# A change to a kernel

A Trainium2 kernel in raw Bass. Each change is traced through the code before it is run; then its result is given, and at the end why.

## The inputs

From the reference program:

~~~python
D_MODEL = 1024
BATCH = 1
SEQ = 256
DEPTH = 2
POOL_WINDOWS = (2, 4, 8, 16)
N_POOL_GROUPS = 4
POOL_GROUP_DIM = 64
POOL_WIDTH = N_POOL_GROUPS * POOL_GROUP_DIM
DIFF_HEADS = 6
DIFF_HEAD_DIM = 64
DIFF_V_DIM = 2 * DIFF_HEAD_DIM
DIFF_QK = 2 * DIFF_HEADS * DIFF_HEAD_DIM
DIFF_WIDTH = DIFF_HEADS * DIFF_V_DIM
DIFF_QBLOCK = 128
CONV_CH = 256
CONV_WIDTH = 31
MOBA_HEADS = 6
MOBA_HEAD_DIM = 128
MOBA_WIDTH = MOBA_HEADS * MOBA_HEAD_DIM
MOBA_BLOCK = 256
MOBA_TOPK = 3
MOBA_QCHUNK = 16
MIX_WIDTH = POOL_WIDTH + DIFF_WIDTH
AB_IN = POOL_WIDTH + 2 * DIFF_QK + DIFF_WIDTH
CD_IN = 2 * CONV_CH + 3 * MOBA_WIDTH
D_FF = -(-8 * D_MODEL // (3 * 256)) * 256
N_AB = (DEPTH + 1) // 2
N_CD = DEPTH // 2
EPS = 1e-6
NEG = -1e30
kernel_name = "hybrid_pool_diffattn_conformer_moba_trunk"
_drawn_inputs = setup_inputs
def setup_inputs(seed: int = 0) -> dict:
    key = jax.random.key(seed)
    ks = jax.random.split(key, 20)
    f32 = jnp.float32
    def nrm(k, shape, s):
        return jax.random.normal(k, shape, f32) * s
    return {
        "x": nrm(ks[0], (BATCH, SEQ, D_MODEL), 1.0),
        "norm_mix_g": 1.0 + nrm(ks[1], (DEPTH, D_MODEL), 0.02),
        "norm_ffn_g": 1.0 + nrm(ks[2], (DEPTH, D_MODEL), 0.02),
        "norm_final_g": 1.0 + nrm(ks[3], (D_MODEL,), 0.02),
        "ab_w_in": nrm(ks[4], (N_AB, D_MODEL, AB_IN), D_MODEL ** -0.5),
        "ab_w_out": nrm(ks[5], (N_AB, MIX_WIDTH, D_MODEL), MIX_WIDTH ** -0.5),
        "pool_w": nrm(ks[6], (N_AB, N_POOL_GROUPS, POOL_GROUP_DIM, POOL_GROUP_DIM), POOL_GROUP_DIM ** -0.5),
        "pool_scale": 1.0 + nrm(ks[7], (N_AB, POOL_WIDTH), 0.02),
        "diff_lambda": nrm(ks[8], (N_AB, 4, DIFF_HEAD_DIM), 0.1),
        "diff_subln_g": 1.0 + nrm(ks[9], (N_AB, DIFF_V_DIM), 0.02),
        "cd_w_in": nrm(ks[10], (N_CD, D_MODEL, CD_IN), D_MODEL ** -0.5),
        "cd_w_out": nrm(ks[11], (N_CD, MIX_WIDTH, D_MODEL), MIX_WIDTH ** -0.5),
        "conv_w": nrm(ks[12], (N_CD, CONV_WIDTH, CONV_CH), CONV_WIDTH ** -0.5),
        "conv_b": nrm(ks[13], (N_CD, CONV_CH), 0.02),
        "conv_ln_g": 1.0 + nrm(ks[14], (N_CD, CONV_CH), 0.02),
        "conv_ln_b": nrm(ks[15], (N_CD, CONV_CH), 0.02),
        "ffn_w_gate": nrm(ks[16], (DEPTH, D_MODEL, D_FF), D_MODEL ** -0.5),
        "ffn_w_up": nrm(ks[17], (DEPTH, D_MODEL, D_FF), D_MODEL ** -0.5),
        "ffn_w_down": nrm(ks[18], (DEPTH, D_FF, D_MODEL), D_FF ** -0.5),
    }
def setup_inputs(seed=0):
    import zlib
    import numpy as np
    out = dict(_drawn_inputs(seed))
    spreads = {}
    factors = {'norm_ffn_g': 3.253,
     'norm_final_g': 3.013,
     'pool_scale': 7.182,
     'diff_subln_g': 3.933,
     'conv_b': 5.781,
     'conv_ln_g': 8.0,
     'conv_ln_b': 8.0}
    for name, (base, spread) in spreads.items():
        noise = np.random.default_rng([zlib.crc32(name.encode()), seed]).standard_normal(out[name].shape)
        drawn = base * np.exp(spread * noise) if base else spread * noise
        out[name] = __import__('jax').numpy.asarray(drawn.astype(out[name].dtype))
    for name, factor in factors.items():
        out[name] = (out[name] * factor).astype(out[name].dtype)
    return out
~~~

## The kernel

This version passes the check below. Parts that the changes do not touch are left out, as marked.

~~~python
import math
from contextlib import ExitStack
import concourse.bass as bass
from concourse import mybir
F32 = mybir.dt.float32
F32R = mybir.dt.float32r
BF16 = mybir.dt.bfloat16
ALU = mybir.AluOpType
ACT = mybir.ActivationFunctionType
AX_X = mybir.AxisListType.X
P = 128
HALVES = 2
# ... lines 13 to 23 left out
FIRST_PARTS = 3
RAW_SLOTS = 3
SLOTS = 6
LOADS = 2
# ... lines 28 to 34 stand in the diff
def half_of_acts(l, i):
    return (i + sum(i - 2 >= a for a in SEVEN_AT[l])) % 2
def places():
    loads, preps, place = [], [], {}
# ... lines 39 to 54 left out
    for l in range(2):
# ... lines 56 to 61 left out
        for i in range(NCH):
            if i in SEVEN_AT[l]:
# ... lines 64 to 69 left out
                down = load(("down", l, i - 1), SPARE)
# ... lines 71 to 102 left out
def trunk(nc, x, x_cols, norm_mix_g, norm_ffn_g, norm_final_g, params_in, slabs, out):
    SEQ, D = x.shape
    KC = D // P
# ... lines 106 to 122 left out
    def up_slab(l, i):
        return place["up", l, i, 0]
    def down_slab(l, i):
        return place["down", l, i]
    def seven_no(l, i):
        return len(SEVEN_AT[0]) * l + SEVEN_AT[l].index(i)
    def in_seven(l, i):
        return i in SEVEN_AT[l] or i - 1 in SEVEN_AT[l]
    ctx = ExitStack()
    with ctx:
        def sb(name, shape, dt=F32):
            return ctx.enter_context(nc.sbuf_tensor(name, shape, dt))
        def sem(name):
            return ctx.enter_context(nc.semaphore(name))
# ... lines 137 to 179 left out
        forms = spare[:, :].rearrange("p (h k t) -> p h k t", h=HALVES, k=KC)
        bank = ctx.enter_context(nc.psum_tensor("bank", [P, 8, 512], F32))
# ... lines 182 to 196 left out
        xT_hi, xT_lo = (xT[:, :, s, :, :].rearrange("p k n t -> p n k t") for s in range(2))
# ... lines 198 to 226 left out
        gain_loaded = sem("gain_loaded")
        params_loaded = sem("params_loaded")
        out_stored = sem("out_stored")
        raw_loaded = [sem(f"raw_loaded{i}") for i in range(RAW_SLOTS + 1)]
        block_sum = sem("block_sum")
        low_copied = sem("low_copied")
        x_kept = sem("x_kept")
        forms_made = sem("forms_made")
        forms_hi_ready = sem("forms_hi_ready")
        forms_ready = sem("forms_ready")
        seven_copied = sem("seven_copied")
        seven_added = sem("seven_added")
        half_loaded = [sem(f"half_loaded{i}") for i in range(PARTED - FIRST_SLABS)]
# ... lines 240 to 242 left out
        slab_used = sem("slab_used")
# ... lines 244 to 257 left out
        xt_lo = sem("xt_lo")
# ... lines 259 to 291 left out
        up_done = sem("up_done")
# ... lines 293 to 308 left out
        def norm_no(st, half=0, b=0):
            return 4 * (st - 1) + 2 * half + b
# ... lines 311 to 332 left out
        def _(sp):
            def load(n):
                key, r, free = loads[n]
                for what, count in free or ():
                    sp.wait_ge({"lo": lo_ready, "forms": forms_ready, "sum": block_sum}[what], count)
# ... lines 338 to 342 left out
            def load_first(s):
# ... lines 344 to 352 left out
                if s == 0:
                    sp.dma_start(x_rest[:, 4:KC, :], cols_of[:, 4:KC, :]).then_inc(cols_loaded[3], 16)
            def load_gain(st):
                g = [norm_ffn_g[0:1, :], norm_mix_g[1:2, :], norm_ffn_g[1:2, :], norm_final_g][st - 1]
                if st > 1:
                    sp.wait_ge(normed, norm_no(st))
# ... lines 359 to 369 left out
            def load_x():
                sp.wait_ge(cols_lo, KC)
# ... lines 372 to 379 left out
            for b in range(2):
                c = slice(b * HALFD, (b + 1) * HALFD)
                sp.wait_ge((normed, last_scaled)[b], (norm_no(4) + 1, 1)[b])
                sp.dma_start(out[0:P, c], h[:, 0, c]).then_inc(out_stored, 16)
            sp.wait_ge(normed, norm_no(4) + 2)
            sp.dma_start(out[P:2 * P, 3 * D // 4:], h[:, 1, 3 * D // 4:]).then_inc(out_stored, 16)
            sp.wait_ge(normed, norm_no(4) + 3)
# ... lines 387 to 390 left out
        def _(pool):
# ... lines 392 to 405 left out
            pool.wait_ge(cols_lo, KC)
# ... lines 407 to 423 left out
        def _(act):
            A = nc.scalar.activation
            def split_hi(s):
                r, made = preps[s]
                if FIRST_SLABS <= s < PARTED:
                    part_his(s)
                act.wait_ge(raw_loaded[r], made)
                if s >= SLOTS:
                    act.wait_ge(slab_used, s - SLOTS + 1)
                c = slice((FIRST_PARTS * 512 if s < FIRST_SLABS else SLAB // 2) if s < PARTED else 0, SLAB)
                A(w_hi[:, s % SLOTS, c], raw_of(r, c), ACT.Copy).then_inc(hi_ready, 1)
# ... lines 435 to 465 left out
            def norm_hi(st, half, blocks=(0, 1)):
                for b in blocks:
                    act.wait_ge(normed_t, norm_no(st, half, b) + 1)
                    A(xT_hi[:, half, 4 * b:4 * b + 4, :], bank[:, 6 + b, :].rearrange("p (k t) -> p k t", k=4),
                      ACT.Copy).then_inc(xt_hi, 1)
            def q_evac(g, sub=0):
                if g == 0:
                    act.wait_ge(*((q_done, 1) if sub == 0 else (slab_used, mix0[0] + NAT[0] + 2)))
                    A(qT[:, sub, :], bank[:, Q_FIRST[sub], 0:SEQ], ACT.Copy).then_inc((q_half, q_copied)[sub], 1)
                    return
                act.wait_ge(q_done, g + 1)
                A(qT.rearrange("p s t -> p (s t)"), bank[:, QK_BANKS[g][0], :], ACT.Copy).then_inc(q_copied, 1)
# ... lines 478 to 493 left out
            def copy_tile(j, sub):
                if sub < 3:
                    act.wait_ge(tile_done, 3 * j + sub + 1)
                else:
                    act.wait_ge(slab_used, mix0[1] + NAT[1] + 2 * j + 2)
                if j and sub == 0:
                    act.wait_ge(scored, 3 + j)
                A((qT, kT)[sub // 2][:, sub % 2, :], bank[:, QK_PAIR_BANKS[sub % 2], 0:SEQ], ACT.Copy).then_inc(tile_copied, 1)
# ... lines 502 to 507 left out
            def probT_evac(l, j):
                g = 3 * l + j
                for hd in range(1 + l):
                    act.wait_ge(prob_t, 2 * g + hd + 1)
                    A(probT[:, hd, :, :].rearrange("p b q -> p (b q)"), bank[:, PROB_T_BANKS[j][hd], 0:3 * P],
                      ACT.Copy).then_inc(probT_a, 1)
# ... lines 514 to 519 left out
            def y_hi_evac(l, j):
                act.wait_ge(y_t, 3 * l + j + 1)
                A(yT_hi[:, :, 2 + 2 * j:4 + 2 * j, :],
                  bank[:, Y_BANK[l][j], :].rearrange("p (h k t) -> p h k t", h=2, k=2), ACT.Copy).then_inc(y_hi, 1)
            def mix0_act():
# ... lines 525 to 528 left out
                for half in range(HALVES):
                    act.wait_ge(pow_done, pow_no("norm", 0, half))
                    act.wait_ge(slab_used, 2)
                    A(v[:, half, 0:512], bank[:, 4 + half, :], ACT.Copy, scale=rstd[:, half:half + 1])\
                        .then_inc(nat_copied, 1)
                for half in range(HALVES):
                    act.wait_ge(slab_used, 4)
# ... lines 536 to 545 left out
                A(u_in[:, :, UPAD:], bank[:, 6, :].rearrange("p (c t) -> p c t", c=2), ACT.Copy).then_inc(branch_act, 1)
# ... lines 547 to 563 left out
                for c in range(2):
                    A(yT_hi[:, :, c, :], bank[:, POOL_BANK, c * 256:(c + 1) * 256].rearrange("p (h t) -> p h t", h=2),
                      ACT.Copy, scale=chan[:, c, TAPS + 3:TAPS + 4]).then_inc(branch_act, 1)
# ... lines 567 to 575 left out
            def mix1_act():
                m, o, f = mix0[1], out0[1], ffn0[1]
                def gate_tanh(half):
                    act.wait_ge(*((nat_done, 1) if half == 0 else (slab_used, m + 2)))
                    A(tmp_t[:, half, :], bank[:, 4, 256:512], ACT.Tanh, scale=0.5).then_inc(branch_act, 1)
                def v_evac(half):
                    act.wait_ge(*((nat_done, 2) if half == 0 else (slab_used, m + 4)))
                    A(v[:, half, 0:512], bank[:, 5, :], ACT.Copy).then_inc(nat_copied, 1)
                def last_v_evac(half):
                    act.wait_ge(*((nat_done, 3) if half == 0 else (slab_used, m + 5)))
                    A(v[:, half, 512:768], bank[:, 4 + half, 0:256], ACT.Copy).then_inc(nat_copied, 1)
# ... lines 587 to 636 left out
                A(yT_hi[:, :, 0:2, :].rearrange("p h c t -> p c h t"),
                  conv_acc.rearrange("p c (h t) -> p c h t", h=2), ACT.Copy, scale=0.5).then_inc(branch_act, 1)
# ... lines 639 to 645 left out
            def last_scale(half):
# ... lines 647 to 649 left out
                A(h[:, half, c], gained[:, 1 - half, :], ACT.Copy, scale=rstd[:, half:half + 1]).then_inc(last_scaled, 1)
            def ffn_act(l):
                U = 2 * NCH * l
                def silu(i, half, p):
                    if half == 0:
                        act.wait_ge(up_done, up_no(l, i))
                    else:
                        act.wait_ge(slab_used, up_slab(l, i) + 2)
                    A(tmp_t[:, p, :], bank[:, 4 + p, 0:256], ACT.Silu).then_inc(silu_done, 1)
                def at_hi_evac(n, p, ip, half):
                    act.wait_ge(act_t, turn_no(l, n))
                    A(actT_hi[:, half, 2 * ip:2 * ip + 2, :].rearrange("p k t -> p (k t)"),
                      bank[:, 6 + p, 0:256], ACT.Copy).then_inc(at_hi, 1)
                f = ffn0[l]
                norm_squares(2 * l + 1, 0)
                norm_hi(2 * l + 1, 0)
                split_his(f + 3)
                for b in range(2):
                    act.wait_ge(xt_lo, norm_no(2 * l + 1, 0, b) + 1)
                    A(forms[:, 0, 4 * b:4 * b + 4, :], bank[:, 6 + b, :].rearrange("p (k t) -> p k t", k=4),
                      ACT.Copy).then_inc(x_kept, 1)
                norm_squares(2 * l + 1, 1)
                silu(0, 0, 0)
                norm_hi(2 * l + 1, 1)
                split_his(f + 4)
                silu(1, 0, 1)
                at_hi_evac(0, 0, 0, 0)
                split_his(f + 5)
# ... lines 678 to 683 left out
                def pair_low(i, q):
                    act.wait_ge(slab_used, up_slab(l, i) + q + 1)
                    act.wait_ge(act_ready, U + 2 * i + q - 1)
                    b = 4 + 2 * q
                    A(gate_up[:, q, :, :], bank[:, b:b + 2, SEQ:2 * SEQ], ACT.Copy).then_inc(low_copied, 1)
# ... lines 689 to 691 left out
                def act_hi(n, q, ip):
                    act.wait_ge(act_ready, U + n + 1)
                    A(actT_hi[:, :, 2 * ip + q, :], act_sb[:, q, :].rearrange("p (h t) -> p h t", h=HALVES),
                      ACT.Copy).then_inc(at_hi, 1)
                def chunk(i, p):
                    s = up_slab(l, i) + 3
                    pair_low(i, 0)
                    split_hi(s)
                    gate_silu(2 * i, 0)
                    split_hi(s + 1)
                    if i == 2 and SEVEN_AT[l]:
                        forms_split()
                    act_hi(2 * i, 0, p)
                    pair_low(i, 1)
                    split_hi(s + 2)
                    gate_silu(2 * i + 1, 1)
                    act_hi(2 * i + 1, 1, p)
                def second_before_seven(i, p):
                    a = i + 2
                    pair_low(i, 0)
                    split_hi(up_slab(l, i + 1) + 1)
                    gate_silu(2 * i, 0)
                    split_hi(place["down", l, i])
                    act_hi(2 * i, 0, p)
                    if i == 2:
                        forms_split()
                    pair_low(i, 1)
                    split_hi(place["b11", l, a])
                    gate_silu(2 * i + 1, 1)
                    act_hi(2 * i + 1, 1, p)
                    split_sum_hi(l, a, "t1")
                def chunk_before_seven(i, p):
# ... lines 724 to 732 left out
                def forms_split():
                    act.wait_ge(forms_made, l + 1)
                    A(forms_hi[:, :, :, :], forms[:, :, :, :], ACT.Copy).then_inc(forms_hi_ready, 1)
                def seven_copy(a):
                    act.wait_ge(slab_used, place["b11", l, a] + 1)
                    act.wait_ge(act_ready, U + 2 * a - 1)
                    A(sum_a, bank[:, 4, :], ACT.Copy).then_inc(seven_copied, 1)
# ... lines 740 to 744 left out
                def seven_hi(a, j):
                    act.wait_ge(act_t, seven_turn_no(l, a, j))
                    half, ip = SEVEN_HALF[j], half_of_acts(l, a + SEVEN_CHUNK[j])
                    A(actT_hi[:, half, 2 * ip:2 * ip + 2, :].rearrange("p k t -> p (k t)"),
                      bank[:, SEVEN_TURN_BANK[j], 0:256], ACT.Copy).then_inc(at_hi, 1)
                def seven(a):
                    split_hi(place["down", l, a - 1])
                    seven_copy(a)
                    split_hi(place["b22", l, a])
                    split_hi(place["b21", l, a])
                    split_sum_hi(l, a, "t4")
                    seven_silu(a, 0)
                    split_hi(place["down", l, a + 1])
                    seven_silu(a, 1)
                    seven_hi(a, 0)
                    split_hi(up_slab(l, a + 2))
# ... lines 761 to 764 left out
                    split_hi(up_slab(l, a + 2) + 1)
                    seven_hi(a, 3)
                    split_hi(place["down", l, a])
                for i in range(2, NCH - 1):
                    if i + 1 in SEVEN_AT[l]:
                        chunk_before_seven(i, half_of_acts(l, i))
                    elif i + 2 in SEVEN_AT[l]:
                        if i == 2 or in_seven(l, i - 1):
                            split_hi(up_slab(l, i + 1))
                        second_before_seven(i, half_of_acts(l, i))
                    elif i in SEVEN_AT[l]:
                        seven(i)
                    elif not in_seven(l, i):
                        chunk(i, half_of_acts(l, i))
                        if i + 3 in SEVEN_AT[l]:
                            split_hi(up_slab(l, i + 2))
# ... lines 781 to 800 left out
            act.dma_start(first_cols, x_cols[:, 0:KC + SEQ]).then_inc(cols_loaded[0], 16)
# ... lines 802 to 816 left out
        def _(dve):
            V = nc.vector
            chain = [0]
            def link(ins):
                chain[0] += 1
                ins.then_inc(dve_chain, 1)
                dve.wait_ge(dve_chain, chain[0])
            def split_lo(s):
                if FIRST_SLABS <= s < PARTED:
                    part_los(s)
                dve.wait_ge(hi_ready, s + 1)
                c = slice((FIRST_PARTS * 512 if s < FIRST_SLABS else SLAB // 2) if s < PARTED else 0, SLAB)
                V.tensor_tensor(w_lo[:, s % SLOTS, c], raw_of(preps[s][0], c),
                                w_hi[:, s % SLOTS, c].bitcast(F32), ALU.subtract).then_inc(lo_ready, 1)
# ... lines 831 to 858 left out
            def norm_rows():
                for half in range(HALVES):
# ... lines 861 to 863 left out
                    V.tensor_scalar(meansq[:, half:half + 1], meansq[:, half:half + 1], sumsq[:, n + 1:n + 2],
                                    1.0 / D, ALU.add, ALU.mult).then_inc(pow_asked, 1)
# ... lines 866 to 870 left out
            def norm_add(st, half):
                for b in range(2):
                    if half and b:
                        dve.wait_ge(slab_used, (ffn0[0], mix0[1], ffn0[1], SLABS)[st - 1])
# ... lines 875 to 877 left out
                    V.tensor_tensor(hp, bank[:, 2 * half + b, :], hp, ALU.add).then_inc(h_added, 1)
# ... lines 879 to 904 left out
            def first_columns():
                dve.wait_ge(acc_done, 12)
                V.tensor_tensor(h[:, 1, 0:HALFD], bank[:, 2, :], h[:, 1, 0:HALFD], ALU.add).then_inc(h_added, 1)
            def last_columns():
                edge = slice(HALFD + 256, 2 * HALFD)
                dve.wait_ge(h_added, 15)
                dve.wait_ge(normed, norm_no(4) + 1)
                V.tensor_tensor(gained[:, 0, :], h[:, 1, 0:HALFD], gain[:, 0:HALFD], ALU.mult).then_inc(gain_used, 1)
                dve.wait_ge(squared, 19)
                V.tensor_scalar(meansq[:, 1:2], sumsq[:, 2:3], EPS, None, ALU.add).then_inc(dve_chain, 1)
                chain[0] += 1
                dve.wait_ge(edge_done, 1)
                V.tensor_tensor(h[:, 1, HALFD:], bank[:, 3, :], h[:, 1, HALFD:], ALU.add).then_inc(h_added, 1)
                dve.wait_ge(slab_used, SLABS)
                dve.wait_ge(h_added, 16)
                V.tensor_tensor(h[:, 1, edge], bank[:, 4, 0:256], h[:, 1, edge], ALU.add).then_inc(h_added, 1)
# ... lines 921 to 930 left out
            def norm_lo(st, half, blocks=(0, 1)):
                for b in blocks:
                    dve.wait_ge(xt_hi, norm_no(st, half, b) + 1)
                    hi, lo = (t[:, half, 4 * b:4 * b + 4, :] for t in (xT_hi, xT_lo))
                    V.tensor_tensor(lo, bank[:, 6 + b, :].rearrange("p (k t) -> p k t", k=4), hi.bitcast(F32),
                                    ALU.subtract).then_inc(xt_lo, 1)
            def k_evac(g):
# ... lines 938 to 940 left out
                else:
                    dve.wait_ge(slab_used, mix0[0] + NAT[0] + 2 * g + 2)
# ... lines 943 to 1006 left out
            def y_lo_evac(l, j):
                dve.wait_ge(y_hi, 3 * l + j + 1)
                if (l, j) == (0, 2):
                    for half in range(HALVES):
                        V.tensor_tensor(yT_lo[:, half, 6:8, :].rearrange("p k t -> p (k t)"),
                                        bank[:, Y_BANK[0][2], 256 * half:256 * half + 256],
                                        yT_hi[:, half, 6:8, :].rearrange("p k t -> p (k t)").bitcast(F32),
                                        ALU.subtract).then_inc((y_half_lo, y_lo)[half], 1)
                    return
                V.tensor_tensor(yT_lo[:, :, 2 + 2 * j:4 + 2 * j, :],
                                bank[:, Y_BANK[l][j], :].rearrange("p (h k t) -> p h k t", h=2, k=2),
                                yT_hi[:, :, 2 + 2 * j:4 + 2 * j, :].bitcast(F32), ALU.subtract).then_inc(y_lo, 1)
# ... lines 1019 to 1039 left out
            def pool_means():
                V.tensor_tensor(dT[0:64, :, :], u_even[0:64, :, UPAD:], per_count[0:64, :, :], ALU.mult)
                link(V.tensor_tensor(dT[64:P, :, :], u_odd[64:P, :, UPAD:], per_count[64:P, :, :], ALU.mult))
                V.tensor_tensor(dT[:, :, :], dT[:, :, :], u_in[:, :, UPAD:], ALU.subtract).then_inc(pooled, 1)
# ... lines 1044 to 1091 left out
            def conv(n):
                for _ in range(n):
# ... lines 1094 to 1102 left out
                    else:
                        dve.wait_ge(conv_step, k - 1)
                        V.scalar_tensor_tensor(conv_acc[:, c, :], src, w, conv_acc[:, c, :],
                                               ALU.mult, ALU.add).then_inc(conv_step, 1)
                    conv_n[0] += 1
            def mix1_dve():
                m, o, f = mix0[1], out0[1], ffn0[1]
                def gated_branch(half):
                    dve.wait_ge(branch_act, 3 + half + 1)
                    V.scalar_tensor_tensor(tmp_a[:, half, :], tmp_t[:, half, :], 1.0, bank[:, 4, 0:256],
                                           ALU.add, ALU.mult).then_inc(branch_dve, 1)
# ... lines 1114 to 1165 left out
                V.tensor_scalar(meansq[:, 2:4], mv[:, :, 1], EPS, None, ALU.add).then_inc(pow_asked, 1)
# ... lines 1167 to 1178 left out
                for c in range(2):
                    last = V.tensor_scalar(conv_acc[:, c, :], bank[:, 5, c * 256:(c + 1) * 256],
                                           chan[:, c, TAPS + 1:TAPS + 2], chan[:, c, TAPS + 2:TAPS + 3],
                                           ALU.mult, ALU.add)
                link(last)
                V.scalar_tensor_tensor(conv_acc[:, :, :], conv_in[:, :, 0:SEQ], 1.0, conv_acc[:, :, :],
                                       ALU.add, ALU.mult).then_inc(branch_dve, 1)
# ... lines 1186 to 1188 left out
                for half in range(HALVES):
                    last = V.scalar_tensor_tensor(
                        yT_lo[:, half, 0:2, :], conv_acc[:, :, half * P:(half + 1) * P], 0.5,
                        yT_hi[:, half, 0:2, :].bitcast(F32), ALU.mult, ALU.subtract)
                last.then_inc(branch_lo, 1)
            def ffn_dve(l):
# ... lines 1195 to 1197 left out
                    V.tensor_tensor(tmp_a[:, p, :], bank[:, 4 + p, 256:512], tmp_t[:, p, :], ALU.mult)\
                        .then_inc(act_ready, 1)
                def at_lo_evac(n, np_, ip, half):
                    dve.wait_ge(at_hi, U + n + 1)
                    hi = actT_hi[:, half, 2 * ip:2 * ip + 2, :].rearrange("p k t -> p (k t)")
                    lo = actT_lo[:, half, 2 * ip:2 * ip + 2, :].rearrange("p k t -> p (k t)")
                    V.tensor_tensor(lo, bank[:, 6 + np_, 0:256], hi.bitcast(F32), ALU.subtract).then_inc(at_lo, 1)
                def make_forms():
                    n = KC // 2
                    a11, a12, a21, a22 = (forms[:, h, k:k + n, :] for h in range(2) for k in (0, n))
                    link(V.tensor_tensor(forms[:, 1, :, :], xT_hi[:, 1, :, :].bitcast(F32),
                                         xT_lo[:, 1, :, :].bitcast(F32), ALU.add))
                    dve.wait_ge(x_kept, 2 * l + 2)
                    link(V.tensor_tensor(a22, a21, a22, ALU.add))
                    link(V.tensor_tensor(a21, a11, a21, ALU.subtract))
                    link(V.tensor_tensor(a11, a22, a11, ALU.subtract))
                    V.tensor_tensor(a12, a12, a11, ALU.subtract).then_inc(forms_made, 1)
                f = ffn0[l]
                if l == 1:
                    split_lo_half(f + 1, 1)
                    split_lo_half(f + 2, 0)
                norm_add(2 * l + 1, 0)
                norm_scale(2 * l + 1, 0)
# ... lines 1221 to 1239 left out
                split_los(f + 5)
                activate(2, 0)
                split_los(f + 6, f + 7)
                at_lo_evac(1, 1, 1, 0)
                activate(3, 1)
                at_lo_evac(2, 0, 0, 1)
                make_forms()
                at_lo_evac(3, 1, 1, 1)
                def pair_sum(i, q):
                    b = 4 + 2 * q
                    if i == NCH - 1:
                        dve.wait_ge(*((up_done, last_up_no(q)) if l == 0 else (slab_used, up_slab(l, i) + q + 1)))
                        V.reduce_sum(gate_up[:, q, :, :], bank[:, b:b + 2, :].rearrange("p m (s t) -> p m t s", s=2),
                                     AX_X).then_inc(summed, 1)
                    else:
                        dve.wait_ge(low_copied, 2 * (len(LOW_AT[0]) if l else 0) + 2 * LOW_AT[l].index(i) + q + 1)
                        V.tensor_tensor(gate_up[:, q, :, :], bank[:, b:b + 2, 0:SEQ], gate_up[:, q, :, :],
                                        ALU.add).then_inc(summed, 1)
# ... lines 1258 to 1261 left out
                def act_lo(n, q, ip):
                    dve.wait_ge(at_hi, U + n + 1)
                    V.tensor_tensor(actT_lo[:, :, 2 * ip + q, :], act_sb[:, q, :].rearrange("p (h t) -> p h t", h=HALVES),
                                    actT_hi[:, :, 2 * ip + q, :].bitcast(F32), ALU.subtract).then_inc(at_lo, 1)
                def chunk(i, p):
                    s = up_slab(l, i) + 3
                    pair_sum(i, 0)
                    split_lo(s)
                    swiglu(2 * i, 0)
                    split_lo(s + 1)
                    act_lo(2 * i, 0, p)
                    if i == 2 and SEVEN_AT[l]:
                        split_forms()
                    pair_sum(i, 1)
                    split_lo(s + 2)
                    swiglu(2 * i + 1, 1)
                    act_lo(2 * i + 1, 1, p)
                def split_forms():
                    dve.wait_ge(forms_hi_ready, l + 1)
                    V.tensor_tensor(forms_lo[:, :, :, :], forms[:, :, :, :], forms_hi[:, :, :, :].bitcast(F32),
                                    ALU.subtract).then_inc(forms_ready, 1)
                def block_add(a, m):
                    raws = place["raw", l, a]
                    for r, made in ((raws[0], raws[1]), (raws[2],), (), (raws[3],))[m]:
# ... lines 1286 to 1288 left out
                    V.tensor_tensor(o, p, q, ALU.subtract).then_inc(block_sum, 1)
                def seven_lo(a, *names):
                    for name in names:
                        split_lo(place[name, l, a])
                def second_before_seven(i, p):
                    a = i + 2
                    pair_sum(i, 0)
                    split_lo(up_slab(l, i + 1) + 1)
                    swiglu(2 * i, 0)
                    split_lo(down_slab(l, i))
                    act_lo(2 * i, 0, p)
                    if i == 2:
                        split_forms()
                    pair_sum(i, 1)
                    seven_lo(a, "b11")
                    swiglu(2 * i + 1, 1)
                    block_add(a, 0)
                    act_lo(2 * i + 1, 1, p)
                    block_add(a, 1)
                def chunk_before_seven(i, p):
# ... lines 1309 to 1319 left out
                def seven_add(a, m):
# ... lines 1321 to 1327 left out
                    dve.wait_ge(slab_used, place[name, l, a] + 1)
                    V.tensor_tensor(o, bank[:, b, :], i, ALU.add).then_inc(seven_added, 1)
# ... lines 1330 to 1334 left out
                def seven_act_lo(a, j):
# ... lines 1336 to 1338 left out
                    V.tensor_tensor(lo, bank[:, SEVEN_TURN_BANK[j], 0:256], hi.bitcast(F32),
                                    ALU.subtract).then_inc(at_lo, 1)
                def seven(a):
# ... lines 1342 to 1352 left out
                    split_lo(down_slab(l, a + 1))
# ... lines 1354 to 1358 left out
                    seven_gate(a, 2)
                    seven_gate(a, 3)
                    split_lo(up_slab(l, a + 2))
                    seven_act_lo(a, 2)
                    split_lo(up_slab(l, a + 2) + 1)
                    seven_act_lo(a, 3)
                    split_lo(down_slab(l, a))
                for i in range(2, NCH - 1):
                    if i + 1 in SEVEN_AT[l]:
                        chunk_before_seven(i, half_of_acts(l, i))
                    elif i + 2 in SEVEN_AT[l]:
                        if i == 2 or in_seven(l, i - 1):
                            split_lo(up_slab(l, i + 1))
                        second_before_seven(i, half_of_acts(l, i))
                    elif i in SEVEN_AT[l]:
                        seven(i)
                    elif not in_seven(l, i):
                        chunk(i, half_of_acts(l, i))
                        if i + 3 in SEVEN_AT[l]:
                            split_lo(up_slab(l, i + 2))
# ... lines 1379 to 1420 left out
        def _(pe):
# ... lines 1422 to 1431 left out
            def unit(s, static, half, b, width=512, slabs=2, release=False, done=None, st=None,
                     midway=None):
                per = KC // slabs
                for k in range(KC):
                    if k == KC // 2 and midway:
                        midway()
                    if st is not None and k % 4 == 0:
                        pe.wait_ge(xt_lo, norm_no(st, half, k // 4) + 1)
# ... lines 1440 to 1444 left out
                    if release and k % per == per - 1:
                        last.then_inc(slab_used, 1)
                if not release:
                    last.then_inc(done, 1)
            def first_unit(s, b0):
# ... lines 1450 to 1456 left out
                for k in range(KC):
# ... lines 1458 to 1471 left out
                    if k % 4 == 3:
                        last.then_inc(slab_used, 1)
# ... lines 1474 to 1479 left out
            def norm_transposes(st, half, blocks=(0, 1)):
                for b in blocks:
                    pe.wait_ge(normed, norm_no(st, half, b) + 1)
                    if half:
                        pe.wait_ge(xt_lo, norm_no(st, 0, b) + 1)
                    for k in range(4):
                        last = T.transpose(bank[:, 6 + b, k * P:(k + 1) * P], xn[:, (4 * b + k) * P:(4 * b + k + 1) * P],
                                           ident[:, :])
                    last.then_inc(normed_t, 1)
            def qk_tile(j, sub, b, c, ks=range(KC), release=False):
                s = NAT[0] + 2 * j
                for k in ks:
# ... lines 1492 to 1496 left out
                    if release and k % 4 == 3:
                        last.then_inc(slab_used, 1)
                return last
            def qk_pair_tile(j, sub):
# ... lines 1501 to 1510 left out
                for k in range(KC):
                    _, lo = w_part(s + k // 4, (k % 4) * 512 + sub * P, P)
                    last = T.matmul(bank[:, b, 0:SEQ], lo, xT_hi[:, :, k, :], start=False, stop=k == KC - 1)
                    if sub == 3 and k % 4 == 3:
                        last.then_inc(slab_used, 1)
# ... lines 1516 to 1619 left out
            def rows_product(s, static, half, b, act_hi, act_lo, first, last_slab, slabs=1, release=None):
# ... lines 1621 to 1625 left out
                if b and (half if release is None else release):
                    last.then_inc(slab_used, slabs)
# ... lines 1628 to 1756 left out
            def ffn(l):
                U, f = 2 * NCH * l, ffn0[l]
                def up(i, half, n, static, st=None, midway=None):
                    if n >= 2:
                        pe.wait_ge(act_ready, U + n - 1)
                    unit(up_slab(l, i), static, half, 4 + i,
                         release=half == 1, done=up_done, st=st, midway=midway)
# ... lines 1764 to 1771 left out
                def down(i, n, static, half, ip, first=False, final=False, between=None, blocks=(0, 1), slabs=1, release=None):
                    pe.wait_ge(at_lo, U + n + 1)
                    for b in blocks:
                        rows_product(down_slab(l, i), static, half, b, actT_hi[:, half, 2 * ip:2 * ip + 2, :],
                                     actT_lo[:, half, 2 * ip:2 * ip + 2, :], first, final, slabs, release)
                        if b == 0 and between:
                            between()
                st = 2 * l + 1
                up(0, 0, 0, f, st=st)
                def second_half_transposes():
                    pe.wait_ge(x_kept, 2 * l + 2)
                    norm_transposes(st, 1)
                up(1, 0, 1, f + 2, midway=second_half_transposes)
                pe.wait_ge(xt_lo, norm_no(st) + 3)
                transposes(0, 0)
                up(0, 1, 2, f, st=st)
                transposes(1, 1)
                up(1, 1, 3, f + 2)
                transposes(2, 0)
                down(0, 0, f + 4, 0, 0, first=True)
                down(0, 2, f + 4, 1, 0, first=True)
                transposes(3, 1)
                def pair(s, static, b, done=None):
                    pe.wait_ge(lo_ready, s + 1)
                    for m in range(2):
                        for k in range(KC):
                            hi, _ = w_part(static, 2 * k * P + m * P, P)
                            T.matmul(bank[:, b + m, :], hi, xT[:, k, :, :, :], start=k == 0, stop=False)
                        for k in range(KC):
                            _, lo = w_part(static, 2 * k * P + m * P, P)
                            last = T.matmul(bank[:, b + m, 0:SEQ], lo, xT_hi[:, :, k, :], start=False, stop=k == KC - 1)
                    last.then_inc(done or slab_used, 1)
                def chunk(i, halves=(0, 1)):
                    s, d = up_slab(l, i), before(l, i)
# ... lines 1806 to 1811 left out
                def product(name, a, b, hi, lo):
# ... lines 1813 to 1817 left out
                    last.then_inc(slab_used, 1)
                def seven(a):
# ... lines 1820 to 1845 left out
                    product("t4", a, 6, *a22)
                    down(b, 2 * a, down_slab(l, b), 1, half_of_acts(l, b), between=lambda: turn(1), release=False)
                    down(b, 2 * a + 1, down_slab(l, b), 0, half_of_acts(l, b), between=lambda: turn(2), release=True)
                    turn(3)
                e = NCH - 1
                for i in range(2, e):
                    if i in SEVEN_AT[l]:
                        seven(i)
                    elif not in_seven(l, i):
                        chunk(i, (0,) if l == 0 and i == e - 1 else (0, 1))
                def final_by_tiles(half):
                    a_hi, a_lo = (t[:, half, 2 * LAST_ACT[l]:2 * LAST_ACT[l] + 2, :] for t in (actT_hi, actT_lo))
                    pe.wait_ge(lo_ready, down_slab(l, e) + 1)
                    for k in range(2):
                        pe.wait_ge(at_lo, U + 2 * e + 1 + k)
                        for b in range(2):
                            hi, lo = w_part(down_slab(l, e), k * D + b * HALFD, HALFD)
                            last = split_product(bank[:, 2 * half + b, :], a_hi[:, k, :], a_lo[:, k, :], hi, lo,
                                                 False, k == 1)
                            if k == 1:
                                last.then_inc(acc_done, 1)
                d, used = before(l, e), up_done if l == 0 else slab_used
                pe.wait_ge(act_ready, U + 2 * e - 1)
                pair(up_slab(l, e), up_slab(l, e), 4, used)
                pe.wait_ge(at_lo, U + 2 * e)
                pair(up_slab(l, e) + 1, up_slab(l, e) + 1, 6, used)
                down(d, 2 * e - 1, down_slab(l, d), 0, half_of_acts(l, d))
                final_by_tiles(0)
                if l == 0:
                    down(e - 2, 2 * e - 3, down_slab(l, e - 2), 1, half_of_acts(l, e - 2), slabs=3)
                    down(d, 2 * e - 1, down_slab(l, d), 1, half_of_acts(l, d))
                    norm_transposes(st + 1, 0, (0,))
                    down(e, 2 * e + 1, down_slab(l, e), 1, LAST_ACT[l], final=True,
                         between=lambda: norm_transposes(st + 1, 0, (1,)))
                else:
                    down(d, 2 * e - 1, down_slab(l, d), 1, half_of_acts(l, d), blocks=(0,))
                    down(e, 2 * e + 1, down_slab(l, e), 1, LAST_ACT[l], final=True, blocks=(0,))
                    down(d, 2 * e - 1, down_slab(l, d), 1, half_of_acts(l, d), blocks=(1,))
                    a_hi, a_lo = (t[:, 1, 2 * LAST_ACT[l]:2 * LAST_ACT[l] + 2, :] for t in (actT_hi, actT_lo))
                    for c in (0, 256):
                        for k in range(2):
                            hi, lo = w_part(down_slab(l, e), k * D + HALFD + c, 256)
                            o = bank[:, 4, 0:256] if c else bank[:, 3, 0:256]
                            last = split_product(o, a_hi[:, k, :], a_lo[:, k, :], hi, lo, c > 0 and k == 0, k == 1)
                        last.then_inc(slab_used if c else edge_done, 1)
# ... lines 1891 to 1896 left out
def kernel(**inputs):
# ... lines 1898 to 1920 left out
    for l in range(2):
# ... lines 1922 to 1931 left out
        gate, up, down = (a[k][l] for k in ("ffn_w_gate", "ffn_w_up", "ffn_w_down"))
# ... lines 1933 to 1954 left out
~~~

## The check

Each version is built for the chip and then run in the instruction-level simulator with its race detector on. The run must end, and the outputs must be finite and agree with the reference within bounds. A version can fail by a data race, a semaphore race, a deadlock, NaN or inf, wrong values, a read of memory that it has not written, or a refusal by the build. The simulator fills memory that was never written with NaN and refuses most reads of bytes that still belong to an earlier tile. The race detector takes semaphore waits and drains, with what follows from them, as order. Queue order serves between TensorE's matmuls and transposes, except in the row-tile case below; on another engine it does not order a compute instruction's write after an earlier compute instruction's read, whatever the distance. It also counts as data races, when nothing orders them, two engines on one PSUM bank and 32-partition quadrant, reads included; two matmuls from different row tiles of one tiling mode into one bank and quadrant; and two Pool instructions in which different Q7 cores both read or both write the same 16 partitions, the cores being counted from each operand's start partition. A wait on an engine's compute instruction covers its earlier compute instructions. Most reads of SBUF or PSUM bytes last written under another tensor's name are refused, padding included.

## Change 1, to the kernel above

~~~diff
--- before.py
+++ after.py
@@ -28,7 +28,7 @@
 OUT_ROWS = ((2, 0, 4, 6), (2, 4, 6, 0))
 NAT = (4, 5)
 NCH = 11
-SEVEN_AT = ((4,), (4,))
+SEVEN_AT = ((6,), (3, 7))
 SPARE = RAW_SLOTS
 def before(l, i):
     return i - 2 if i - 2 in SEVEN_AT[l] else i - 1
~~~

### Trace

1. The diff has one hunk. `SEVEN_AT` goes from `((4,), (4,))` to `((6,), (3, 7))`. No buffer, PSUM bank or semaphore is declared differently. What moves is control flow: which chunks take `seven`, `chunk_before_seven` and `second_before_seven`, the keys in `places()`, and the values of `half_of_acts`, `before`, `seven_no` and `in_seven`.

2. Index helpers. `seven_no(l, i)` is `len(SEVEN_AT[0]) * l + SEVEN_AT[l].index(i)`. It gives 0 for (0,6), 1 for (1,3) and 2 for (1,7), distinct and contiguous, so unequal tuple lengths do no harm here. `before(0,8)` is 6, `before(1,5)` is 3, `before(1,9)` is 7 and `before(1,10)` is 9. Each chunk that follows a pair gets a legal predecessor.

3. Layer 0, a=6, on ACT, with `range(2, NCH - 1)` being 2..9.
   - i=2: `chunk`, with `if i == 2 and SEVEN_AT[l]: forms_split()`.
   - i=3: `chunk`, then `i + 3 in SEVEN_AT[l]` gives `split_hi(up_slab(l, 5))`.
   - i=4: `second_before_seven`. `in_seven(0,3)` is false, so the first slab of chunk 5 is not split twice. It then splits `up_slab(l,5)+1`, down 4, b11 of 6 and t1 of 6.
   - i=5: `chunk_before_seven`. i=6: `seven`. i=7 is skipped. i=8 and 9: `chunk`.
   
   DVE follows the same branches and calls `split_forms` at i=2. No split is missed or doubled in the printed calls.

4. The end of layer 0. PE runs `chunk(9, (0,))` and later `down(e - 2, ...)` with e-2=8. Chunk 8 is ordinary (7 is the second half of the pair), so its down slab is a normal one. The tail of layer 0 keeps its form.

5. Layer 1, second pair, a=7. i=5 satisfies `i + 2 in SEVEN_AT[l]`, and `in_seven(1,4)` is true because 3 is in the tuple. `seven(3)` splits both slabs of chunk 5 through `up_slab(l, a + 2)` and `+ 1`, and i=5 opens with `split_hi(up_slab(l, 6))`. i=6 is `chunk_before_seven`, i=7 is `seven`, i=9 is `chunk`. This pair has all its lead-in.

6. Layer 1, first pair, a=3. Its `second_before_seven` would be i=1, but the loop starts at 2. At i=2 the first test, `if i + 1 in SEVEN_AT[l]`, is true, so `chunk_before_seven(2, ...)` is taken and the other branches are skipped. Question: does another printed line do the lost work? That work is `split_hi(place["b11", l, a])` and `split_sum_hi(l, a, "t1")` on ACT, `seven_lo(a, "b11")`, `block_add(a, 0)` and `block_add(a, 1)` on DVE, and the forms split.

7. The prologue. DVE runs `split_los(f + 5)` and `split_los(f + 6, f + 7)`, then `make_forms()` and `at_lo_evac(3, 1, 1, 1)`, with no later split before the loop. With the first up slabs at f..f+3 and down 0 at f+4, slabs f+5..f+7 fit chunk 2's two up slabs and one down. So `up_slab+1` and the down that i=1 would have split are covered, but b11 and t1 of a=3 are not. ACT's printed `seven(3)` splits down 2, b22, b21, t4 and later slabs; b11 appears only as an operand of `seven_copy`'s wait.

8. The forms split. The printed callers are `chunk` at i==2 and `second_before_seven` at i==2; neither runs in layer 1 now. `split_forms` waits `forms_hi_ready >= l + 1`, and `forms_ready` is also what SP's `load` awaits under "forms". The body of `chunk_before_seven` (lines 724 to 732 and 1309 to 1319) is left out; under the old setting it ran only at i=3, where b11, the sum and high split of t1, and the forms were already done.

9. The consequence. `split_hi` adds one to `hi_ready`, and `split_lo(s)` waits `hi_ready >= s + 1`. With two slabs never split, a later `split_lo(s)` waits for a count that ACT falls short of by two. PE then lacks `lo_ready`, `slab_used` stops, and ACT's `act.wait_ge(slab_used, s - SLOTS + 1)` stops as well. `seven_copy(3)` waits for `place["b11", l, a] + 1` uses, which PE cannot supply. The waits close on each other across ACT, DVE and PE, and SP may stall on `forms_ready`.

10. Weighing. Layer 0 and the pair at 7 trace clean. The pair at 3 has no lead-in chunk inside the loop, so its b11 and t1 splits and the forms split have no printed issuer. A hang is met on every schedule, ahead of any possible stale read. A build refusal from the hidden `places()` is less likely. The forecast is a deadlock in layer 1's feed-forward, unless the unseen `chunk_before_seven` covers i=2.

Verdict before the run: it deadlocks (chance of passing: 9 in 100).

### Result

The version deadlocked.

~~~text
DeadlockException: Deadlock detected!
simulate(): machine quiescent with 43 timeline(s) still parked — deadlock:
  core 0 I-1135: parked on SemWait { wait: SyncWait { sync_type: semaphore, id: 120, ant_name: Some("block_sum"), wait_mode: sem_ge_imm, wait_value: Some(6), wait_reg: None }, receive_overhead_ns: 4 }
  core 0 I-2202: parked on SemWait { wait: SyncWait { sync_type: semaphore, id: 136, ant_name: Some("hi_ready"), wait_mode: sem_ge_imm, wait_value: Some(75), wait_reg: None }, receive_overhead_ns: 7 }
  core 0 I-289: parked on SemWait { wait: SyncWait { sync_type: semaphore, id: 125, ant_name: Some("forms_ready"), wait_mode: sem_ge_imm, wait_value: Some(2), wait_reg: None }, receive_overhead_ns: 0 }
[cut]
~~~

## Trying a fix

Steps 6 to 9 found it: the printed loop starts at 2, so pair 3 loses its lead-in, including `split_forms`, whence `forms_ready` at 2; `block_sum` at 6 and `hi_ready` at 75 fit the missing sum and splits. The message is cut. `(4, 8)` restores lead-ins for both.

~~~diff
--- before.py
+++ after.py
@@ -29,5 +29,5 @@
 NAT = (4, 5)
 NCH = 11
-SEVEN_AT = ((6,), (3, 7))
+SEVEN_AT = ((6,), (4, 8))
 SPARE = RAW_SLOTS
 def before(l, i):
~~~

Layer 1 keeps two pairs. Chunks 2 and 6 take `second_before_seven`, 3 and 7 take `chunk_before_seven`, and chunk 2 splits the forms. A start of 7 beside 4 would collide at chunk 5, so the second pair moves to 8. The new risk is that pair 8 and 9 meets the tail directly: `before(1, 10)` is 8, and left-out bank waits or load counts may not fit. That keeps the odds moderate. Chance of passing: 57 in 100.

The patched version passed the check.

The patched version passed, though it was not run on a chip. The patch cures the fault and keeps two layer 1 pairs, giving up starts 3 and 7. The feared clash at the tail did not appear. Two readings need correction: "restores lead-ins for both" is wrong, since pair 7 had its own at i=5; and `split_forms` hangs on `if i == 2`, so a lead-in at i=1 would not have called it. The printed `block_add` raises `block_sum`, and its printed calls do not run for pair 3, but that the count of 6 includes them rests on left-out lines. The patch puts back the lead-in and the forms split together and also moves the second pair, so its pass does not tell which of the missing parts would have stopped the run alone.

## Why change 1 failed

A `wait_ge` can pass only if enough increments are issued. With `(3, 7)`, `chunk_before_seven` takes i=2 in layer 1, so no printed call of `split_forms` runs there, and the message shows a wait for `forms_ready` at 2 unmet. The debugging page of the Trainium skill names unsatisfiable waits as a cause of hangs, so a chip would likely hang too (not run). Before the change, `(4,)` in layer 1 put `second_before_seven` at i=2, the loop's first iteration, where its own `if i == 2` also called the forms split.

The trace in hindsight. Steps 6 and 8 decided it: the lead-in that the loop never visits, and the forms split, whose printed callers do not run in layer 1.

Step 9's route is borne out only in part. Parks on `hi_ready` and `forms_ready` were shown, but the park on `block_sum` was not foreseen: step 9 leaves out the block sums that step 6 had listed. Its "falls short of by two" rests on the unprinted `split_sum_hi`.

Step 7's slab layout rested on the left-out `places()`, and step 8 left the body of `chunk_before_seven` open. The failing run shows that layer 1's forms wait was unmet and that the build accepted the layout. The pass of the patched version bears out that two pairs in one layer, and unequal tuple lengths, are no fault in themselves, as step 2 held for `seven_no`.

To carry over. When a table moves a special iteration earlier in a loop, check that each lead-in iteration (here a-2) still falls inside the loop's range or that its work is issued elsewhere, and count per layer the calls guarded by a fixed index such as `if i == 2` against the semaphore values awaited.
